# A change to a kernel

A Trainium2 kernel in raw Bass. Each change is traced through the code before it is run; then its result is given, and at the end why.

## The inputs

From the reference program:

~~~python
D_MODEL = 1024
BATCH = 1
SEQ = 512
DEPTH = 1
N_META = 16
BLOCK_Q = 128
RMS_EPS = 1e-6
FOX_HEADS = 8
FOX_HEAD_DIM = 64
FOX_WIDTH = FOX_HEADS * FOX_HEAD_DIM
FORGET_BIAS_INIT = 3.0
MLA_HEADS = 8
MLA_Q_RANK = 384
MLA_KV_RANK = 256
MLA_NOPE_DIM = 64
MLA_ROPE_DIM = 32
MLA_QK_DIM = MLA_NOPE_DIM + MLA_ROPE_DIM
MLA_V_DIM = 64
MLA_WIDTH = MLA_HEADS * MLA_V_DIM
ROPE_THETA = 10000.0
MIX_WIDTH = FOX_WIDTH + MLA_WIDTH
IN_SPLITS = [FOX_WIDTH, FOX_WIDTH, FOX_WIDTH, FOX_HEADS, MLA_Q_RANK, MLA_KV_RANK, MLA_ROPE_DIM]
IN_OFFSETS = [sum(IN_SPLITS[:i + 1]) for i in range(len(IN_SPLITS) - 1)]
IN_COLS = sum(IN_SPLITS)
N_GROUPS = 4
EXPERTS_PER_GROUP = 8
N_EXPERTS = N_GROUPS * EXPERTS_PER_GROUP
TOP_K = 2
D_EXPERT = 256
kernel_name = "hymba_fox_mla_hier_moe"
_drawn_inputs = setup_inputs
def setup_inputs(seed: int = 0) -> dict:
    key = jax.random.key(seed)
    ks = jax.random.split(key, 24)
    f32 = jnp.float32
    def nrm(k, shape, scale):
        return jax.random.normal(k, shape, f32) * scale
    def gain(k, shape):
        return 1.0 + 0.02 * jax.random.normal(k, shape, f32)
    return {
        "x": nrm(ks[0], (BATCH, SEQ, D_MODEL), 1.0),
        "meta_tokens": nrm(ks[1], (N_META, D_MODEL), 1.0),
        "g_attn": gain(ks[2], (DEPTH, D_MODEL)),
        "w_in": nrm(ks[3], (DEPTH, D_MODEL, IN_COLS), D_MODEL ** -0.5),
        "b_f": FORGET_BIAS_INIT + 0.1 * jax.random.normal(ks[4], (DEPTH, FOX_HEADS), f32),
        "g_fox_q": gain(ks[5], (DEPTH, FOX_HEAD_DIM)),
        "g_fox_k": gain(ks[6], (DEPTH, FOX_HEAD_DIM)),
        "g_q_lat": gain(ks[7], (DEPTH, MLA_Q_RANK)),
        "w_uq": nrm(ks[8], (DEPTH, MLA_Q_RANK, MLA_HEADS * MLA_QK_DIM), MLA_Q_RANK ** -0.5),
        "g_kv_lat": gain(ks[9], (DEPTH, MLA_KV_RANK)),
        "w_ukv": nrm(ks[10], (DEPTH, MLA_KV_RANK, MLA_HEADS * (MLA_NOPE_DIM + MLA_V_DIM)), MLA_KV_RANK ** -0.5),
        "g_mla_q": gain(ks[11], (DEPTH, MLA_QK_DIM)),
        "g_mla_k": gain(ks[12], (DEPTH, MLA_QK_DIM)),
        "g_fox_out": gain(ks[13], (DEPTH, FOX_WIDTH)),
        "g_mla_out": gain(ks[14], (DEPTH, MLA_WIDTH)),
        "w_o": nrm(ks[15], (DEPTH, MIX_WIDTH, D_MODEL), MIX_WIDTH ** -0.5),
        "g_ffn": gain(ks[16], (DEPTH, D_MODEL)),
        "w_group": nrm(ks[17], (DEPTH, D_MODEL, N_GROUPS), D_MODEL ** -0.5),
        "b_group": nrm(ks[18], (DEPTH, N_GROUPS), 0.01),
        "w_expert": nrm(ks[19], (DEPTH, D_MODEL, N_EXPERTS), D_MODEL ** -0.5),
        "b_expert": nrm(ks[20], (DEPTH, N_EXPERTS), 0.01),
        "w1": nrm(ks[21], (DEPTH, N_EXPERTS, D_MODEL, D_EXPERT), D_MODEL ** -0.5),
        "w3": nrm(ks[22], (DEPTH, N_EXPERTS, D_MODEL, D_EXPERT), D_MODEL ** -0.5),
        "w2": nrm(ks[23], (DEPTH, N_EXPERTS, D_EXPERT, D_MODEL), D_EXPERT ** -0.5),
    }
def setup_inputs(seed=0):
    import zlib
    import numpy as np
    out = dict(_drawn_inputs(seed))
    spreads = {}
    factors = {'g_fox_q': 2.904,
     'g_fox_k': 3.538,
     'g_q_lat': 3.333,
     'g_kv_lat': 2.785,
     'g_mla_q': 3.109,
     'g_mla_k': 3.626,
     'g_fox_out': 2.803,
     'g_mla_out': 3.446,
     'g_ffn': 3.317,
     'b_group': 6.445,
     'b_expert': 4.269}
    for name, (base, spread) in spreads.items():
        noise = np.random.default_rng([zlib.crc32(name.encode()), seed]).standard_normal(out[name].shape)
        drawn = base * np.exp(spread * noise) if base else spread * noise
        out[name] = __import__('jax').numpy.asarray(drawn.astype(out[name].dtype))
    for name, factor in factors.items():
        out[name] = (out[name] * factor).astype(out[name].dtype)
    return out
~~~

## The kernel

This version passes the check below. Parts that the changes do not touch are left out, as marked.

~~~python
from contextlib import ExitStack
import concourse.bass as bass
from concourse import mybir
F32 = mybir.dt.float32
BF16 = mybir.dt.bfloat16
I32 = mybir.dt.int32
U32 = mybir.dt.uint32
ALU = mybir.AluOpType
ACT = mybir.ActivationFunctionType
X = mybir.AxisListType.X
P = 128
EPS = 1e-6
NEG = -1e30
ARENA = 16512
D = 1024
SEQ = 512
META = 16
L = SEQ + META
NT = SEQ // P
MT = NT
TOKEN_TILES = [MT] + list(range(NT))
DK = D // P
H = 8
HD = 64
FOX = H * HD
FOX_AUG = HD + 2
QR = 384
KVR = 256
ROPE = 32
HALF = ROPE // 2
NOPE = 64
MQK = NOPE + ROPE
MLA = H * HD
QRK = QR // P
KVRK = KVR // P
QUP = H * MQK
KVUP = H * (NOPE + HD)
IN_COLS = 3 * FOX + H + QR + KVR + ROPE
NG = 4
EPG = 8
NE = NG * EPG
F = 256
FK = F // P
SLOTS = 64
RING = 4
ROUTE = NG + NE
BLOCKS = {
# ... lines 48 to 51 left out
    "ckv": (3 * FOX + H + QR, KVR + ROPE),
}
BLOCK_ORDER = ["ffcq", "v", "k", "q", "ckv"]
def rows(t):
# ... lines 56 to 61 stand in the diff
    steps = [("turn", ("x", t)) for t in TOKEN_TILES]
    for n, u in enumerate(units):
        steps.append(("project", u))
# ... lines 65 to 71 left out
def build(nc, a, out, slots=SLOTS):
# ... lines 73 to 84 left out
    UNITS = H * NT
    heads = [(ph, h, i) for ph in range(2) for h in range(H) for i in range(NT)]
    with ExitStack() as ctx:
        sem_names = {}
        def sem(name):
            sem_names[name] = ctx.enter_context(nc.semaphore(name))
            return sem_names[name]
        end = [ARENA]
        def place(name, shape, dt, offset):
            return nc.alloc_sbuf_tensor_at(name, shape, dt, offset=offset)
# ... lines 95 to 98 left out
        def new(name, shape, dt=F32):
            n = 1
            for s in shape[1:]:
                n *= s
            return place(name, shape, dt, region(n * (2 if dt == BF16 else 4)))
        SLOT = (2 * DK * F + FK * D) * 4
        ring = region(RING * SLOT)
        w13 = [place(f"w13_{s}", [P, 2, DK, F], F32, ring + s * SLOT) for s in range(RING)]
        w2s = [place(f"w2_{s}", [P, FK, D], F32, ring + s * SLOT + 2 * DK * F * 4) for s in range(RING)]
# ... lines 108 to 115 left out
        qT = place("qT", [MQK, H, SEQ], F32, r_qk)
        kT = place("kT", [MQK, H, L], F32, r_qk + H * SEQ * 4)
# ... lines 118 to 129 left out
        uT = place("uT", [P, DK, L], F32, r_u)
        o_all = place("o_all", [P, NT, D], F32, r_u)
        ysb = [place(f"ysb{b}", [slots, D], F32, r_u + 4096 * b) for b in range(2)]
        r_l = region((QRK * SEQ + KVRK * L) * 4)
        cqT = place("cqT", [P, QRK, SEQ], F32, r_l)
        ckvT = place("ckvT", [P, KVRK, L], F32, r_l + QRK * SEQ * 4)
        w_ob = place("w_ob", [P, DK - WO_A, D], F32, r_l)
        r_p = region(9344)
        xs = [place(f"xs{b}", [P, DK, P], F32, r_p + 4096 * b) for b in range(2)]
# ... lines 139 to 152 stand in the diff
        causal = new("causal", [P, P], BF16)
        identb = new("identb", [P, P], BF16)
        before = new("before", [P, P], BF16)
        onesb = new("onesb", [P, P], BF16)
        rope_cs = new("rope_cs", [P, NT + 1, ROPE])
        g_attn = new("g_attn_c", [P, DK])
        g_ffn = new("g_ffn_c", [P, DK])
        g_mix = new("g_mix_c", [P, DK])
        g_ql = new("g_ql_c", [P, QRK])
        g_kvl = new("g_kvl_c", [P, KVRK])
        gc_fox = [new("gc_foxq", [FOX_AUG, 1]), new("gc_foxk", [FOX_AUG, 1])]
        gc_mla = [new("gc_mlaq", [MQK, 1]), new("gc_mlak", [MQK, 1])]
        gr_q = new("gr_q", [P, ROPE])
        gr_k = new("gr_k", [P, ROPE])
        bf_b = new("bf_b", [P, H])
# ... lines 168 to 171 left out
        kr = new("kr", [P, NT + 1, ROPE])
        krr = new("krr", [P, NT + 1, ROPE])
        kr_ss = new("kr_ss", [P, NT + 1])
# ... lines 175 to 182 stand in the diff
        b_route = new("b_route", [P, ROUTE])
        lg = new("lg", [P, NG + 4 + NE])
# ... lines 185 to 187 left out
        ghot = new("ghot", [P, NG])
        gprod = new("gprod", [P, EPG, NG])
# ... lines 190 to 212 left out
        eps_c = new("eps_c", [P, 1])
        over = new("over", [P, 1], I32)
        assert end[0] <= 229344, end[0]
        ps = ctx.enter_context(nc.psum_tensor("ps", [P, 8, 512], F32))
        def pair(b, n):
            return ps[:, b:b + 2, :].rearrange("p a n -> p (a n)")[:, 0:n]
        u2_rows = nc.dram_tensor("u2_rows", [SEQ, D], F32).ap()
        table = nc.dram_tensor("table", [SEQ * NE, 1], I32).ap()
        MAIN = NE * slots
# ... lines 222 to 227 stand in the diff
        wup_in, wo_in, route_in = sem("wup_in"), sem("wo_in"), sem("route_in")
        act_step, dve_step, pool_step = sem("act_step"), sem("dve_step"), sem("pool_step")
# ... lines 230 to 237 left out
        scored, maxed, exped = sem("scored"), sem("maxed"), sem("exped")
        pm_turned, p_turned, pm_copied, p_copied = (sem("pm_turned"), sem("p_turned"), sem("pm_copied"),
                                                    sem("p_copied"))
        pv_done, sums_inv, o_done = sem("pv_done"), sem("sums_inv"), sem("o_done")
# ... lines 242 to 252 left out
        w13_in = [sem(f"w13_in{s}") for s in range(RING)]
        w2_in = [sem(f"w2_in{s}") for s in range(RING)]
        xg_in = [sem(f"xg_in{b}") for b in range(2)]
        waits_ended = sem("waits_ended")
        xt_done, xt_out, h13_done, silu_done, hT_made = (sem("xt_done"), sem("xt_out"), sem("h13_done"),
                                                         sem("silu_done"), sem("hT_made"))
        y_done, y_copied = sem("y_done"), sem("y_copied")
# ... lines 260 to 266 left out
        x_tiles = a["x"][0].rearrange("(t p) d -> t p d", p=P)
        w_in_v = a["w_in"][0].rearrange("(p k) n -> p k n", k=DK)
        w_o_v = a["w_o"][0].rearrange("(g p k) n -> g p k n", g=2, k=DK // 2)
        w1_v = a["w1"][0].rearrange("e (p k) f -> e p k f", k=DK)
        w3_v = a["w3"][0].rearrange("e (p k) f -> e p k f", k=DK)
        w2_v = a["w2"][0].rearrange("e (m p) n -> e p m n", p=P)
        y_main = y_rows[0:MAIN, :].rearrange("(e r) d -> e r d", r=slots)
        y_over = y_rows[MAIN:, :].rearrange("(e r) d -> e r d", r=REST)
        y_over_tiles = y_rows[MAIN:, :].rearrange("(n p) d -> n p d", p=P)
        table_by_rank = table.rearrange("(r e) o -> r (e o)", e=NE)
# ... lines 277 to 285 stand in the diff
                count[0] += 1
                instruction.then_inc(signal, 1)
# ... lines 288 to 297 left out
        def unit_emptied(eng, n):
            of_act = lambda u: u[0] == "v"
            if of_act(units[n]):
                eng.wait_ge(v_copied, sum(of_act(u) for u in units[:n + 1]))
# ... lines 302 to 312 stand in the diff
                sp.dma_start(w_in[:, :, c0:c0 + n], w_in_v[:, :, c0:c0 + n]).then_inc(win_in[b], 16)
            sp.dma_start(w_uq[:, :, :], a["w_uq"][0].rearrange("(p k) n -> p k n", k=QRK)).then_inc(wup_in, 16)
            sp.dma_start(w_ukv[:, :, :], a["w_ukv"][0].rearrange("(p k) n -> p k n", k=KVRK)).then_inc(wup_in, 16)
            with nc.allow_non_contiguous_dma("router weights, 36 columns"):
                sp.dma_start(w_route[:, :, 0:NG], a["w_group"][0].rearrange("(p k) n -> p k n", k=DK)
                             ).then_inc(route_in, 16)
                sp.dma_start(w_route[:, :, NG:], a["w_expert"][0].rearrange("(p k) n -> p k n", k=DK)
                             ).then_inc(route_in, 16)
            def load_expert(s, e):
                sp.dma_start(w13[s][:, 0, :, :], w1_v[e]).then_inc(w13_in[s], 16)
                sp.dma_start(w13[s][:, 1, :, :], w3_v[e]).then_inc(w13_in[s], 16)
                sp.dma_start(w2s[s][:, :, :], w2_v[e]).then_inc(w2_in[s], 16)
            sp.wait_ge(projected, len(units))
            load_expert(0, 0)
            load_expert(1, 1)
            sp.dma_start(w_oa[:, 0:4, :], w_o_v[0]).then_inc(wo_in, 16)
            sp.dma_start(w_oa[:, 4:6, :], w_o_v[1][:, 0:2, :]).then_inc(wo_in, 16)
            sp.wait_ge(up_done, NU)
            sp.dma_start(w_ob[:, :, :], w_o_v[1][:, 2:4, :]).then_inc(wo_in, 16)
# ... lines 332 to 341 stand in the diff
                sp.wait_ge(y_done, NE)
                with sp.Fori(0, NE) as e:
                    with sp.Fori(1, SEQ // slots) as c:
                        n = e * (SEQ // slots - 1) + c
                        sp.dma_start(w13[0][:, 0, :, :], w1_v[e]).then_inc(fb_w, 16)
                        sp.dma_start(w13[0][:, 1, :, :], w3_v[e]).then_inc(fb_w, 16)
                        sp.dma_start(w2s[0][:, :, :], w2_v[e]).then_inc(fb_w, 16)
                        sp.wait_ge(fb_stored, n * 16)
                        sp.sem_inc(waits_ended, 1)
            for t in range(NT):
                sp.wait_ge(out_made, t + 1)
                sp.dma_start(out_tiles[t], x[:, t, :]).then_inc(out_stored, 16)
            sp.wait_ge(out_stored, NT * 16)
        @block.gpsimd
        def _(pool):
# ... lines 357 to 363 stand in the diff
            step(pool.memset(causal[:, :], 0.0))
            pool.affine_select(out=causal[:, :], in_=causal[:, :], compare_op=ALU.is_ge, fill=NEG, base=0,
                               pattern=[[-1, P]], channel_multiplier=1).then_inc(masks_made, 1)
            step(pool.memset(tri[:, :], 1.0))
            pool.affine_select(out=tri[:, :], in_=tri[:, :], compare_op=ALU.is_ge, fill=0.0, base=0,
                               pattern=[[1, P]], channel_multiplier=-1).then_inc(masks_made, 1)
            step(pool.memset(before[:, :], 1.0))
            pool.affine_select(out=before[:, :], in_=before[:, :], compare_op=ALU.is_ge, fill=0.0, base=-1,
                               pattern=[[1, P]], channel_multiplier=-1).then_inc(masks_made, 1)
            pool.memset(ones[:, :], 1.0).then_inc(masks_made, 1)
            pool.memset(onesb[:, :], 1.0).then_inc(masks_made, 1)
            pool.iota(tok[:, :], pattern=[[P, NT]], base=0, channel_multiplier=1).then_inc(masks_made, 1)
            step(pool.iota(iota_i[:, :], pattern=[[1, NE]], base=0, channel_multiplier=0))
            pool.tensor_copy(iota_f[:, :], iota_i[:, :]).then_inc(masks_made, 1)
# ... lines 378 to 434 left out
            with pool.Else():
                fetch_outputs(y_rows[0:MAIN, :])
# ... lines 437 to 462 stand in the diff
                act.wait_ge(x_in[t], 16)
                if j >= 2:
                    act.wait_ge(turned, j - 1)
                step(act.activation(xs[j % 2][0:r, :, :].rearrange("p k n -> p (k n)"), src, ACT.Square,
                                    accum_out=ss[j % 2][0:r, 0:1]))
                act.activation(root[j % 2][0:r, 0:1], ss[j % 2][0:r, 0:1], ACT.Sqrt, scale=1.0 / D,
                               bias=eps_c[0:r, :]).then_inc(roots_made, 1)
            def empty_turn(u):
# ... lines 471 to 473 left out
                act.wait_ge(turned, n + 1)
                src = pair(4 + 2 * (n % 2), H * r)[0:FOX_AUG, :].rearrange("p (h c) -> p h c", h=H)
# ... lines 476 to 482 stand in the diff
                r = rows(t)
                bank = ps[0:r, n % 4, :]
                act.wait_ge(projected, n + 1)
                if b == "v":
                    act.activation(vals[0:r, t, :], bank, ACT.Copy).then_inc(v_copied, 1)
                elif b in ("k", "q"):
# ... lines 489 to 494 left out
                    act.activation(root[k % 2][0:r, :], ss[k % 2][0:r, :], ACT.Sqrt, scale=1.0 / HD,
                                   bias=eps_c[0:r, :]).then_inc(roots_made, 1)
                elif b == "ckv" or t != MT:
                    k = root_no[u]
                    w, c0 = (KVR, 0) if b == "ckv" else (QR, H)
                    if b == "ckv":
                        step(act.activation(junk[0:r, :], bank[:, KVR:KVR + ROPE], ACT.Square,
                                            accum_out=kr_ss[0:r, t:t + 1]))
                    step(act.activation(sq[k % 2][0:r, 0:w], bank[:, c0:c0 + w], ACT.Square,
                                        accum_out=ss[k % 2][0:r, 0:1]))
                    act.activation(root[k % 2][0:r, 0:1], ss[k % 2][0:r, 0:1], ACT.Sqrt, scale=1.0 / w,
                                   bias=eps_c[0:r, :]).then_inc(roots_made, 1)
                if u == ("ffcq", NT - 1):
# ... lines 508 to 510 left out
                    act.activation(ff_e[:, :, :], ff_e[:, :, :], ACT.Exp, scale=-1.0).then_inc(ff_exp, 1)
                    act.wait_ge(ff_exp, 1)
                    act.activation(ff_e[:, :, :], ff_e[:, :, :], ACT.Ln, bias=1.0).then_inc(ff_log, 1)
# ... lines 514 to 516 left out
                if by_act(u):
                    empty_turn(u)
# ... lines 519 to 545 stand in the diff
                r = rows(t)
# ... lines 547 to 553 stand in the diff
                b0 = 2 * (n % 2)
                act.wait_ge(up_done, n + 1)
                if n >= 2:
                    act.wait_ge(up_sums, n - 1)
                if kind == "kv":
                    kv = pair(b0, KVUP)[0:r, :].rearrange("p (h c) -> p h c", h=H)
                    act.activation(sq[n % 2][0:r, 0:H * NOPE].rearrange("p (h c) -> p h c", h=H),
                                   kv[:, :, 0:NOPE], ACT.Square).then_inc(up_squares, 1)
                    act.activation(vals[0:r, t, :].rearrange("p (h c) -> p h c", h=H), kv[:, :, NOPE:],
                                   ACT.Copy).then_inc(up_vals, 1)
                else:
                    act.activation(sq[n % 2][0:r, :].rearrange("p (j c) -> p j c", j=2),
                                   ps[0:r, b0:b0 + 2, 0:QUP // 2], ACT.Square).then_inc(up_squares, 1)
                act.wait_ge(up_sums, n + 1)
                act.activation(root[n % 2][0:r, :], ss[n % 2][0:r, :], ACT.Sqrt, scale=1.0 / MQK,
                               bias=eps_c[0:r, :]).then_inc(up_roots, 1)
# ... lines 570 to 591 left out
            def h_norm(i):
# ... lines 593 to 599 left out
                act.activation(root[i % 2][:, 2:3], ss[i % 2][:, 2:3], ACT.Sqrt, scale=1.0 / D,
                               bias=eps_c[:, :]).then_inc(h_roots, 1)
# ... lines 602 to 607 left out
            def route_exps(i):
                act.wait_ge(gmax_made, i + 1)
                act.activation(gexp[:, :], lg[:, 0:NG], ACT.Exp, bias=wt[:, 0:1],
                               accum_out=wt[:, 1:2]).then_inc(gexp_made, 1)
                act.wait_ge(gap_made, i + 1)
                act.activation(wt[:, 4:5], wt[:, 3:4], ACT.Exp).then_inc(gap_exp, 1)
            mix_norm(0)
            for i in range(NT):
                if i + 1 < NT:
                    mix_norm(i + 1)
                h_norm(i)
# ... lines 619 to 630 stand in the diff
                act.activation(ysb[b][:, :], pair(4 + 2 * b, D)[0:slots, :], ACT.Copy).then_inc(y_copied, 1)
# ... lines 632 to 641 stand in the diff
                for b in range(2):
                    act.wait_ge(y_stored[b], 16 * NE // 2)
                with act.Fori(0, NE) as e:
                    with act.Fori(1, SEQ // slots) as c:
                        n = e * (SEQ // slots - 1) + c
# ... lines 647 to 651 left out
                        act.activation(ysb[0][:, :], pair(4, D)[0:slots, :], ACT.Copy).then_inc(fb_y_out, 1)
# ... lines 653 to 656 left out
        def _(dve):
            step = stepper(dve, dve_step)
            dve.memset(eps_c[:, :], EPS).then_inc(eps_made, 1)
# ... lines 660 to 662 left out
            for j, t in enumerate(TOKEN_TILES):
                r = rows(t)
                src = (xm[:, :] if t == MT else x[:, t, :]).rearrange("p (n k) -> p k n", k=DK)
                dve.wait_ge(roots_made, j + 1)
                step(dve.reciprocal(rinv[j % 2][0:r, 0:1], root[j % 2][0:r, 0:1]))
# ... lines 668 to 674 stand in the diff
                    ins = dve.tensor_tensor(
                        uT[:, k0:k0 + DK // 2, cols(t)],
# ... lines 677 to 682 stand in the diff
            dve.memset(gc_mla[1][NOPE:MQK, :], 1.0)
            dve.memset(gc_fox[0][HD:FOX_AUG, :], 1.0)
            dve.memset(gc_fox[1][HD:FOX_AUG, :], 1.0).then_inc(vecs_made, 1)
            def empty_turn(u):
# ... lines 687 to 695 left out
                else:
                    dst, g, kk = (cqT, g_ql, QRK) if b == "ffcq" else (ckvT, g_kvl, KVRK)
# ... lines 698 to 700 left out
            for n, u in enumerate(units):
# ... lines 702 to 713 left out
                if u in stage_no:
# ... lines 715 to 736 left out
                    else:
                        kk, c0, w = (KVRK, 0, KVR) if b == "ckv" else (QRK, H, QR)
# ... lines 739 to 752 left out
                    empty_turn(units[n - 1])
            empty_turn(units[-1])
# ... lines 755 to 778 stand in the diff
                dve.tensor_tensor(tmp[1], a2, sin, ALU.mult)
                dve.tensor_tensor(tmp[2], a1, sin, ALU.mult)
# ... lines 781 to 786 stand in the diff
                        rope_cs[:, :, 0:HALF], rope_cs[:, :, HALF:], [krt[:, j, :, :] for j in range(4)]))
            for n, (kind, t) in enumerate(up_units):
                r = rows(t)
                b0 = 2 * (n % 2)
                st = st_mla[n % 2]
                dve.wait_ge(up_squares, n + 1)
                if kind == "kv":
# ... lines 794 to 908 left out
            def dve_turned(it, s, first):
# ... lines 910 to 912 left out
                if not first or s >= 2:
                    dve.wait_ge(h13_done, e - 1)
# ... lines 915 to 917 left out
            def dve_gate(it, s, first):
                e = it * RING + s
                b = s % 2
                dve.wait_ge(silu_done, e + 1)
                if not first or s >= 2:
                    dve.wait_ge(y_done, e - 1)
                dve.tensor_tensor(hT[b][:, :, :], sil[b][:, :, :],
# ... lines 925 to 936 stand in the diff
            with dve.Fori(1, NE // RING - 1) as it:
                for s in range(RING):
                    dve_expert(it, s)
            for s in range(RING):
                dve_expert(NE // RING - 1, s, last=True)
            tripped = dve.value_load(over[0:1, 0:1], min_val=0, max_val=1)
            with dve.If(tripped > 0):
# ... lines 944 to 950 left out
                dve.wait_ge(y_done, NE)
# ... lines 952 to 963 left out
            for t in range(NT):
                for k in range(2):
# ... lines 966 to 973 left out
                    if k == 1:
                        dve.wait_ge(out_made, t + 1)
# ... lines 976 to 982 stand in the diff
                r = rows(t)
                b0 = 4 + 2 * (n % 2)
# ... lines 985 to 990 stand in the diff
                        for s in earlier:
                            pe.matmul(dst, ones[0:rows(s), :], logf[0:rows(s), s, :], start=(s == MT), stop=False)
                        ins = pe.matmul(dst, tri[:, :], logf[:, t, :], start=not earlier, stop=True)
# ... lines 994 to 1015 left out
            def project(u):
                n = unit_no[u]
                b, t = u
                c0, w = BLOCKS[b]
# ... lines 1020 to 1025 left out
                for k in range(DK):
                    ins = pe.matmul(ps[0:rows(t), n % 4, 0:w], uT[:, k, cols(t)], w_in[:, k, c0:c0 + w],
# ... lines 1028 to 1030 left out
                turn(u) if what == "turn" else project(u)
            def attend(ph):
                g0 = ph * UNITS
# ... lines 1034 to 1066 stand in the diff
                    pe.wait_ge(p_copied, g + 1)
                    for c in range(i + 1):
# ... lines 1069 to 1074 stand in the diff
            pe.wait_ge(turn_act, sum(by_act(u) for u in turns))
            pe.wait_ge(turn_dve, sum(not by_act(u) for u in turns))
            attend(0)
            pe.wait_ge(wup_in, 32)
            pe.wait_ge(o_done, UNITS)
            pe.wait_ge(p_copied, UNITS)
            def turn_up(n):
                kind, t = up_units[n]
# ... lines 1083 to 1176 left out
            def first_products(bank, w, src):
                for j in range(2):
                    for m in range(FK):
                        dst = ps[:, bank, (j * FK + m) * slots:(j * FK + m + 1) * slots]
# ... lines 1181 to 1184 left out
            def second_product(bank, w, src):
                for q in range(2):
                    for m in range(FK):
                        ins = pe.matmul(ps[0:slots, bank + q, :], src[:, m, :], w[:, m, q * 512:(q + 1) * 512],
                                        start=(m == 0), stop=(m == FK - 1))
                return ins
            def turn_gathered(it, s, first):
                e = it * RING + s
                b = s % 2
                pe.wait_ge(xg_in[b], 16 * (RING // 2 * it + s // 2 + 1))
                if not first or s >= 2:
# ... lines 1196 to 1202 stand in the diff
                pe.wait_ge(w13_in[s], 32 * (it + 1))
# ... lines 1204 to 1228 stand in the diff
                with pe.Fori(0, NE) as e:
                    with pe.Fori(1, SEQ // slots) as c:
                        n = e * (SEQ // slots - 1) + c
# ... lines 1232 to 1236 left out
                        first_products(2, w13[0], xt[0]).then_inc(fb_h13, 1)
                        pe.wait_ge(fb_hT, n)
                        second_product(4, w2s[0], hT[0]).then_inc(fb_y, 1)
# ... lines 1240 to 1248 left out
def kernel(**inputs):
# ... lines 1250 to 1255 left out
    for name in _INS:
        v = _np.ascontiguousarray(inputs[name])
        arrays[f"in_{name}"] = v
        args[name] = nc.dram_tensor(f"in_{name}", v.shape, _mybir.dt.from_np(v.dtype), kind="ExternalInput").ap()
    arrays["in_rope"] = rope_table()
    args["rope"] = nc.dram_tensor("in_rope", arrays["in_rope"].shape, F32, kind="ExternalInput").ap()
# ... lines 1262 to 1265 left out
~~~

## The check

Each version is built for the chip and then run in the instruction-level simulator with its race detector on. The run must end, and the outputs must be finite and agree with the reference within bounds. A version can fail by a data race, a semaphore race, a deadlock, NaN or inf, wrong values, a read of memory that it has not written, or a refusal by the build. The simulator fills memory that was never written with NaN and refuses most reads of bytes that still belong to an earlier tile. The race detector takes semaphore waits and drains, with what follows from them, as order. Queue order serves between TensorE's matmuls and transposes, except in the row-tile case below; on another engine it does not order a compute instruction's write after an earlier compute instruction's read, whatever the distance. It also counts as data races, when nothing orders them, two engines on one PSUM bank and 32-partition quadrant, reads included; two matmuls from different row tiles of one tiling mode into one bank and quadrant; and two Pool instructions in which different Q7 cores both read or both write the same 16 partitions, the cores being counted from each operand's start partition. A wait on an engine's compute instruction covers its earlier compute instructions. Most reads of SBUF or PSUM bytes last written under another tensor's name are refused, padding included.

## Change 1, to the kernel above

~~~diff
--- before.py
+++ after.py
@@ -56,6 +56,8 @@
     return META if t == MT else P
 def cols(t):
     return slice(t * P, t * P + rows(t))
+def key_cols(t):
+    return slice(0, META) if t == MT else slice(META + t * P, META + (t + 1) * P)
 def projection_plan():
     units = [(b, t) for b in BLOCK_ORDER for t in TOKEN_TILES if not (b == "q" and t == MT)]
     turned = lambda u: u[0] in ("k", "q", "ckv") or (u[0] == "ffcq" and u[1] != MT)
@@ -139,14 +141,15 @@
         sq = [place(f"sq{b}", [P, QUP], F32, r_p + 3072 * b) for b in range(2)]
         rope_g = place("rope_g", [P, H, ROPE], F32, r_p + 6144)
         rope_t = place("rope_t", [P, 4, H, HALF], F32, r_p + 7168)
-        probs = [place(f"probs{b}", [P, L], F32, r_p + L * 4 * b) for b in range(2)]
-        pT = [place(f"pT{b}", [P, NT + 1, P], F32, r_p + 2 * L * 4 + (NT + 1) * P * 4 * b) for b in range(2)]
+        PROBS = 4
+        probs = [place(f"probs{b}", [P, L], F32, r_p + L * 4 * b) for b in range(PROBS)]
         r_s = region(2 * QUP * 4)
         st_fox = [place(f"st_fox{b}", [P, H, FOX_AUG], F32, r_s + QUP * 4 * b) for b in range(2)]
         st_lat = [place(f"st_lat{b}", [P, QRK, P], F32, r_s + QUP * 4 * b) for b in range(2)]
+        pT = [place(f"pT{b}", [P, NT + 1, P], F32, r_s + (NT + 1) * P * 4 * b) for b in range(2)]
         st_mla = [place(f"st_mla{b}", [P, H, MQK], F32, r_s + QUP * 4 * b) for b in range(2)]
-        krg = place("krg", [P, NT + 1, ROPE], F32, r_s)
-        krt = place("krt", [P, 4, NT + 1, HALF], F32, r_s + (NT + 1) * ROPE * 4)
+        krg = place("krg", [P, NT + 1, ROPE], F32, r_p + 6144)
+        krt = place("krt", [P, 4, NT + 1, HALF], F32, r_p + 6144 + (NT + 1) * ROPE * 4)
         ident = new("ident", [P, P])
         tri = new("tri", [P, P])
         ones = new("ones", [P, P])
@@ -175,8 +178,8 @@
         ss = [new(f"ss{b}", [P, H]) for b in range(2)]
         root = [new(f"root{b}", [P, H]) for b in range(2)]
         rinv = [new(f"rinv{b}", [P, H]) for b in range(2)]
-        nmax = [new(f"nmax{b}", [P, 1]) for b in range(2)]
-        psums = [new(f"psums{b}", [P, 1]) for b in range(2)]
+        nmax = [new(f"nmax{b}", [P, 1]) for b in range(PROBS)]
+        psums = [new(f"psums{b}", [P, 1]) for b in range(PROBS)]
         prinv = [new(f"prinv{b}", [P, 1]) for b in range(2)]
         junk = new("junk", [P, ROPE])
         w_route = new("w_route", [P, DK, ROUTE])
@@ -222,6 +225,7 @@
         REST = SEQ - slots
         y_rows = nc.dram_tensor("y_rows", [MAIN + NE * REST, D], F32).ap()
         consts_in, masks_made, vecs_made = sem("consts_in"), sem("masks_made"), sem("vecs_made")
+        ident_made, early_in, late_in = sem("ident_made"), sem("early_in"), sem("late_in")
         eps_made, dve_gf = sem("eps_made"), sem("dve_gf")
         x_in = [sem(f"x_in{t}") for t in range(NT + 1)]
         win_in = {b: sem(f"win_in_{b}") for b in BLOCK_ORDER}
@@ -277,9 +281,16 @@
         out_tiles = out[0].rearrange("(t p) d -> t p d", p=P)
         def wo_chunk(c):
             return w_oa[:, c, :] if c < WO_A else w_ob[:, c - WO_A, :]
-        def unit_cols(i):
-            n = P * (i + 1)
-            return SEQ - n, SEQ, L
+        AHEAD = 3
+        SINGLES = NT
+        def score_bank(g):
+            i = g % NT
+            return SINGLES if i == NT - 1 else (g // NT * (NT - 1) + i) % SINGLES
+        def bank_user_before(g):
+            return max((f for f in range(g) if score_bank(f) == score_bank(g)), default=-1)
+        def unit_scores(g):
+            return pair(score_bank(g), L)[:, 0:META + P * (g % NT + 1)] if g % NT == NT - 1 else \
+                ps[:, score_bank(g), 0:META + P * (g % NT + 1)]
         def stepper(eng, signal):
             count = [0]
             def step(instruction):
@@ -302,11 +313,13 @@
             else:
                 eng.wait_ge(unit_freed, sum(not of_act(u) for u in units[:n + 1]))
         block = ctx.enter_context(nc.Block())
-        CONSTS = 16
+        EARLY, LATE = 7, 8
         @block.sync
         def _(sp):
             sp.dma_start(xm[:, :], a["meta_tokens"]).then_inc(x_in[MT], 16)
-            for t in range(NT):
+            sp.dma_start(x[:, 0, :], x_tiles[0]).then_inc(x_in[0], 16)
+            sp.dma_start(g_attn[:, :], a["g_attn"][0].rearrange("(p k) -> p k", k=DK)).then_inc(consts_in, 16)
+            for t in range(1, NT):
                 sp.dma_start(x[:, t, :], x_tiles[t]).then_inc(x_in[t], 16)
             for b in BLOCK_ORDER:
                 c0, n = BLOCKS[b]
@@ -332,10 +345,27 @@
             load_expert(3, 3)
             sp.wait_ge(wo_done, NT)
             load_expert(2, 2)
-            with sp.Fori(1, NE // RING) as it:
+            def load_w13(it, s):
+                e = it * RING + s
+                sp.wait_ge(h13_done, e - RING + 1)
+                sp.dma_start(w13[s][:, 0, :, :], w1_v[e]).then_inc(w13_in[s], 16)
+                sp.dma_start(w13[s][:, 1, :, :], w3_v[e]).then_inc(w13_in[s], 16)
+            def load_w2(it, s):
+                e = it * RING + s
+                sp.wait_ge(y_done, e - RING + 1)
+                sp.dma_start(w2s[s][:, :, :], w2_v[e]).then_inc(w2_in[s], 16)
+            for s in range(RING):
+                load_w13(1, s)
+                if s >= 1:
+                    load_w2(1, s - 1)
+            with sp.Fori(2, NE // RING) as it:
                 for s in range(RING):
-                    sp.wait_ge(y_done, it * RING + (s - RING + 1))
-                    load_expert(s, it * RING + s)
+                    load_w13(it, s)
+                    if s >= 1:
+                        load_w2(it, s - 1)
+                    else:
+                        load_w2(it - 1, RING - 1)
+            load_w2(NE // RING - 1, RING - 1)
             sp.wait_ge(over_made, 1)
             tripped = sp.value_load(over[0:1, 0:1], min_val=0, max_val=1)
             with sp.If(tripped > 0):
@@ -357,7 +387,27 @@
             step = stepper(pool, pool_step)
             step(pool.memset(ident[:, :], 0.0))
             pool.affine_select(out=ident[:, :], in_=ident[:, :], compare_op=ALU.not_equal, fill=1.0, base=0,
-                               pattern=[[-1, P]], channel_multiplier=1).then_inc(masks_made, 1)
+                               pattern=[[-1, P]], channel_multiplier=1).then_inc(ident_made, 1)
+            with nc.allow_non_contiguous_dma("small vectors"):
+                def early(dst, src):
+                    pool.dma_start(dst, src).then_inc(early_in, 16)
+                def late_const(dst, src):
+                    pool.dma_start(dst, src).then_inc(late_in, 16)
+                early(bf_b[:, :], a["b_f"][0].partition_broadcast(P))
+                early(g_ql[:, :], a["g_q_lat"][0].rearrange("(p k) -> p k", k=QRK))
+                early(g_kvl[:, :], a["g_kv_lat"][0].rearrange("(p k) -> p k", k=KVRK))
+                early(gc_fox[0][0:HD, :], a["g_fox_q"][0].rearrange("(p o) -> p o", o=1))
+                early(gc_fox[1][0:HD, :], a["g_fox_k"][0].rearrange("(p o) -> p o", o=1))
+                early(gc_mla[0][0:NOPE, :], a["g_mla_q"][0][0:NOPE].rearrange("(p o) -> p o", o=1))
+                early(gc_mla[1][0:NOPE, :], a["g_mla_k"][0][0:NOPE].rearrange("(p o) -> p o", o=1))
+                late_const(gr_q[:, :], a["g_mla_q"][0][NOPE:MQK].partition_broadcast(P))
+                late_const(gr_k[:, :], a["g_mla_k"][0][NOPE:MQK].partition_broadcast(P))
+                late_const(g_mix[:, 0:DK // 2], a["g_fox_out"][0].rearrange("(p k) -> p k", k=DK // 2))
+                late_const(g_mix[:, DK // 2:], a["g_mla_out"][0].rearrange("(p k) -> p k", k=DK // 2))
+                late_const(g_ffn[:, :], a["g_ffn"][0].rearrange("(p k) -> p k", k=DK))
+                late_const(b_route[:, 0:NG], a["b_group"][0].partition_broadcast(P))
+                late_const(b_route[:, NG:], a["b_expert"][0].partition_broadcast(P))
+                late_const(rope_cs[:, :, :], a["rope"].rearrange("(t p) c -> p t c", p=P))
             step(pool.memset(identb[:, :], 0.0))
             pool.affine_select(out=identb[:, :], in_=identb[:, :], compare_op=ALU.not_equal, fill=1.0, base=0,
                                pattern=[[-1, P]], channel_multiplier=1).then_inc(masks_made, 1)
@@ -437,26 +487,8 @@
         @block.scalar
         def _(act):
             step = stepper(act, act_step)
-            with nc.allow_non_contiguous_dma("small vectors"):
-                def const(dst, src):
-                    act.dma_start(dst, src).then_inc(consts_in, 16)
-                const(g_attn[:, :], a["g_attn"][0].rearrange("(p k) -> p k", k=DK))
-                const(g_ql[:, :], a["g_q_lat"][0].rearrange("(p k) -> p k", k=QRK))
-                const(g_kvl[:, :], a["g_kv_lat"][0].rearrange("(p k) -> p k", k=KVRK))
-                const(bf_b[:, :], a["b_f"][0].partition_broadcast(P))
-                const(gc_fox[0][0:HD, :], a["g_fox_q"][0].rearrange("(p o) -> p o", o=1))
-                const(gc_fox[1][0:HD, :], a["g_fox_k"][0].rearrange("(p o) -> p o", o=1))
-                const(gc_mla[0][0:NOPE, :], a["g_mla_q"][0][0:NOPE].rearrange("(p o) -> p o", o=1))
-                const(gc_mla[1][0:NOPE, :], a["g_mla_k"][0][0:NOPE].rearrange("(p o) -> p o", o=1))
-                const(gr_q[:, :], a["g_mla_q"][0][NOPE:MQK].partition_broadcast(P))
-                const(gr_k[:, :], a["g_mla_k"][0][NOPE:MQK].partition_broadcast(P))
-                const(g_mix[:, 0:DK // 2], a["g_fox_out"][0].rearrange("(p k) -> p k", k=DK // 2))
-                const(g_mix[:, DK // 2:], a["g_mla_out"][0].rearrange("(p k) -> p k", k=DK // 2))
-                const(g_ffn[:, :], a["g_ffn"][0].rearrange("(p k) -> p k", k=DK))
-                const(b_route[:, 0:NG], a["b_group"][0].partition_broadcast(P))
-                const(b_route[:, NG:], a["b_expert"][0].partition_broadcast(P))
-                const(rope_cs[:, :, :], a["rope"].rearrange("(t p) c -> p t c", p=P))
             act.wait_ge(eps_made, 1)
+            act.activation(root[0][:, 0:1], eps_c[:, :], ACT.Sqrt)
             for j, t in enumerate(TOKEN_TILES):
                 r = rows(t)
                 src = xm[:, :] if t == MT else x[:, t, :]
@@ -476,7 +508,7 @@
                 if u == ("k", MT):
                     act.wait_ge(vecs_made, 1)
                 which = 0 if u[0] == "q" else 1
-                dst = (qT if u[0] == "q" else kT)[0:FOX_AUG, :, cols(t)]
+                dst = qT[0:FOX_AUG, :, cols(t)] if u[0] == "q" else kT[0:FOX_AUG, :, key_cols(t)]
                 act.activation(dst, src, ACT.Copy, scale=gc_fox[which][:, :]).then_inc(turn_act, 1)
             for n, u in enumerate(units):
                 b, t = u
@@ -519,27 +551,29 @@
             def attend(ph):
                 g0 = ph * UNITS
                 def exp(g):
-                    i = g % NT
-                    c0, _, c2 = unit_cols(i)
                     act.wait_ge(maxed, g + 1)
-                    act.activation(probs[g % 2][:, c0:c2], pair(2 * (g % 2), L)[:, c0:c2], ACT.Exp,
-                                   bias=nmax[g % 2][:, :], accum_out=psums[g % 2][:, :]).then_inc(exped, 1)
-                exp(g0)
-                exp(g0 + 1)
-                for g in range(g0, g0 + UNITS):
+                    act.activation(probs[g % PROBS][:, 0:META + P * (g % NT + 1)], unit_scores(g), ACT.Exp,
+                                   bias=nmax[g % PROBS][:, :], accum_out=psums[g % PROBS][:, :]).then_inc(exped, 1)
+                def copy_meta(g):
+                    act.wait_ge(pm_turned, g + 1)
+                    act.activation(pT[g % 2][0:META, NT, :], ps[0:META, score_bank(g), 0:P], ACT.Copy
+                                   ).then_inc(pm_copied, 1)
+                def output(g):
                     h, i = g % UNITS // NT, g % NT
-                    act.wait_ge(pm_turned, g + 1)
-                    if g >= 2:
-                        act.wait_ge(pv_done, g - 1)
-                    act.activation(pT[g % 2][0:META, NT, :], ps[0:META, 6 + g % 2, 0:P], ACT.Copy
-                                   ).then_inc(pm_copied, 1)
                     act.wait_ge(pv_done, g + 1)
                     act.wait_ge(sums_inv, g + 1)
                     c = ph * FOX + h * HD
-                    act.activation(o_all[:, i, c:c + HD], ps[:, 6 + g % 2, P:P + HD], ACT.Copy,
+                    act.activation(o_all[:, i, c:c + HD], ps[:, score_bank(g), P:P + HD], ACT.Copy,
                                    scale=prinv[g % 2][:, :]).then_inc(o_done, 1)
-                    if g + 2 < g0 + UNITS:
-                        exp(g + 2)
+                for g in range(g0, g0 + AHEAD):
+                    exp(g)
+                for g in range(g0, g0 + UNITS):
+                    copy_meta(g)
+                    if g > g0:
+                        output(g - 1)
+                    if g + AHEAD < g0 + UNITS:
+                        exp(g + AHEAD)
+                output(g0 + UNITS - 1)
             attend(0)
             def empty_up(n):
                 kind, t = up_units[n]
@@ -547,7 +581,7 @@
                 act.wait_ge(up_turned, n + 1)
                 src = pair(4 + 2 * (n % 2), H * r)[0:MQK, :].rearrange("p (h c) -> p h c", h=H)
                 which = 0 if kind == "uq" else 1
-                dst = (qT if kind == "uq" else kT)[:, :, cols(t)]
+                dst = qT[:, :, cols(t)] if kind == "uq" else kT[:, :, key_cols(t)]
                 act.activation(dst, src, ACT.Copy, scale=gc_mla[which][:, :]).then_inc(up_out, 1)
             for n, (kind, t) in enumerate(up_units):
                 r = rows(t)
@@ -619,12 +653,17 @@
                 if i >= 1:
                     route_exps(i - 1)
             route_exps(NT - 1)
-            def act_expert(it, s, first):
+            def silu(it, s, first=False):
                 e = it * RING + s
                 b = s % 2
                 act.wait_ge(h13_done, e + 1)
+                if not first or s >= 2:
+                    act.wait_ge(hT_made, e - 1)
                 act.activation(sil[b][:, :, :], ps[:, 2 + b, 0:FK * slots].rearrange("p (m n) -> p m n", m=FK),
                                ACT.Silu).then_inc(silu_done, 1)
+            def store_rows(it, s, first=False):
+                e = it * RING + s
+                b = s % 2
                 act.wait_ge(y_done, e + 1)
                 if not first or s >= 2:
                     act.wait_ge(y_stored[b], 16 * (RING // 2 * it + s // 2))
@@ -632,10 +671,17 @@
                 act.wait_ge(y_copied, e + 1)
                 act.dma_start(y_main[e, :, :], ysb[b][:, :]).then_inc(y_stored[b], 16)
             for s in range(RING):
-                act_expert(0, s, True)
+                silu(0, s, first=True)
+                if s >= 1:
+                    store_rows(0, s - 1, first=True)
             with act.Fori(1, NE // RING) as it:
                 for s in range(RING):
-                    act_expert(it, s, False)
+                    silu(it, s)
+                    if s >= 1:
+                        store_rows(it, s - 1)
+                    else:
+                        store_rows(it - 1, RING - 1)
+            store_rows(NE // RING - 1, RING - 1)
             act.wait_ge(over_made, 1)
             tripped = act.value_load(over[0:1, 0:1], min_val=0, max_val=1)
             with act.If(tripped > 0):
@@ -668,7 +714,7 @@
                 dve.tensor_scalar(xs[j % 2][0:r, :, :], src, rinv[j % 2][0:r, 0:1], None, ALU.mult
                                   ).then_inc(xs_made, 1)
                 if j == 0:
-                    dve.wait_ge(consts_in, CONSTS * 16)
+                    dve.wait_ge(consts_in, 16)
                 dve.wait_ge(turned, j + 1)
                 for q in range(2):
                     k0 = q * DK // 2
@@ -677,6 +723,7 @@
                         ps[:, 4 + 2 * (j % 2) + q, 0:DK // 2 * r].rearrange("p (k n) -> p k n", k=DK // 2),
                         g_attn[:, k0:k0 + DK // 2].unsqueeze(2).to_broadcast([P, DK // 2, r]), ALU.mult)
                 ins.then_inc(turn_dve, 1)
+            dve.wait_ge(early_in, EARLY * 16)
             dve.tensor_scalar(gc_fox[0][0:HD, :], gc_fox[0][0:HD, :], HD ** -0.5, None, ALU.mult)
             dve.tensor_scalar(gc_mla[0][0:NOPE, :], gc_mla[0][0:NOPE, :], MQK ** -0.5, None, ALU.mult)
             dve.memset(gc_mla[0][NOPE:MQK, :], MQK ** -0.5)
@@ -755,24 +802,21 @@
             def attend(ph):
                 g0 = ph * UNITS
                 def row_max(g):
-                    c0, _, c2 = unit_cols(g % NT)
                     dve.wait_ge(scored, g + 1)
-                    dve.tensor_reduce(nmax[g % 2][:, :], pair(2 * (g % 2), L)[:, c0:c2], X, ALU.max, negate=True
+                    dve.tensor_reduce(nmax[g % PROBS][:, :], unit_scores(g), X, ALU.max, negate=True
                                       ).then_inc(maxed, 1)
-                row_max(g0)
-                row_max(g0 + 1)
+                for g in range(g0, g0 + AHEAD):
+                    row_max(g)
                 for g in range(g0, g0 + UNITS):
                     n = P * (g % NT + 1)
                     dve.wait_ge(p_turned, g + 1)
-                    if g >= 2:
-                        dve.wait_ge(pv_done, g - 1)
                     dve.tensor_copy(pT[g % 2][:, 0:g % NT + 1, :].rearrange("p c n -> p (c n)"),
-                                    ps[:, 4 + g % 2, 0:n]).then_inc(p_copied, 1)
+                                    ps[:, 6 + g % 2, 0:n]).then_inc(p_copied, 1)
                     if g >= 2:
                         dve.wait_ge(o_done, g - 1)
-                    dve.reciprocal(prinv[g % 2][:, :], psums[g % 2][:, :]).then_inc(sums_inv, 1)
-                    if g + 2 < g0 + UNITS:
-                        row_max(g + 2)
+                    dve.reciprocal(prinv[g % 2][:, :], psums[g % PROBS][:, :]).then_inc(sums_inv, 1)
+                    if g + AHEAD < g0 + UNITS:
+                        row_max(g + AHEAD)
             attend(0)
             def rotate(dst1, dst2, a1, a2, cos, sin, tmp):
                 dve.tensor_tensor(tmp[0], a1, cos, ALU.mult)
@@ -781,6 +825,7 @@
                 step(dve.tensor_tensor(tmp[3], a2, cos, ALU.mult))
                 dve.tensor_tensor(dst1, tmp[0], tmp[1], ALU.subtract)
                 return dve.tensor_tensor(dst2, tmp[2], tmp[3], ALU.add)
+            dve.wait_ge(late_in, LATE * 16)
             step(dve.tensor_tensor(krg[:, :, :], kr[:, :, :], gr_k[:, :].unsqueeze(1).to_broadcast([P, NT + 1, ROPE]),
                                    ALU.mult))
             step(rotate(krr[:, :, 0:HALF], krr[:, :, HALF:], krg[:, :, 0:HALF], krg[:, :, HALF:],
@@ -925,12 +970,12 @@
                                   ps[:, 2 + b, FK * slots:2 * FK * slots].rearrange("p (m n) -> p m n", m=FK),
                                   ALU.mult).then_inc(hT_made, 1)
             def dve_expert(it, s, first=False, last=False):
+                dve_gate(it, s, first)
                 if not (last and s == RING - 1):
                     if s == RING - 1:
                         dve_turned(it + 1, 0, False)
                     else:
                         dve_turned(it, s + 1, first)
-                dve_gate(it, s, first)
             dve_turned(0, 0, True)
             for s in range(RING):
                 dve_expert(0, s, first=True)
@@ -976,7 +1021,7 @@
                         dve.sem_inc(yg_used, 1)
         @block.tensor
         def _(pe):
-            pe.wait_ge(masks_made, 9)
+            pe.wait_ge(ident_made, 1)
             def turn(u):
                 n = turn_no[u]
                 b, t = u
@@ -985,6 +1030,7 @@
                 turn_freed(pe, n)
                 if b == "cum":
                     pe.wait_ge(logf_made, 1)
+                    pe.wait_ge(masks_made, 8)
                     for t in TOKEN_TILES:
                         dst = ps[:, b0, t * H:(t + 1) * H]
                         earlier = [] if t == MT else [MT] + list(range(t))
@@ -1034,33 +1080,32 @@
                 depth = FOX_AUG if ph == 0 else MQK
                 def score(g):
                     h, i = g % UNITS // NT, g % NT
-                    c0, c1, c2 = unit_cols(i)
-                    b0 = 2 * (g % 2)
+                    b0, n = score_bank(g), META + P * (i + 1)
                     q = qT[0:depth, h, i * P:(i + 1) * P]
-                    if g >= 2:
-                        pe.wait_ge(exped, g - 1)
-                    pe.matmul(ps[:, b0, c0:c1], q, kT[0:depth, h, 0:c1 - c0], start=True, stop=False)
-                    pe.matmul(ps[:, b0, c1 - P:c1], identb[:, :], causal[:, :], start=False, stop=True)
-                    pe.matmul(ps[:, b0 + 1, 0:META], q, kT[0:depth, h, SEQ:L], start=True, stop=True
-                              ).then_inc(scored, 1)
-                score(g0)
-                score(g0 + 1)
-                for g in range(g0, g0 + UNITS):
-                    h, i = g % UNITS // NT, g % NT
-                    c0, c1, c2 = unit_cols(i)
+                    if bank_user_before(g) >= g0:
+                        pe.wait_ge(o_done, bank_user_before(g) + 1)
+                    for c0 in range(0, n, 512):
+                        c1 = min(n, c0 + 512)
+                        m0 = max(c0, n - P)
+                        pe.matmul(ps[:, b0 + c0 // 512, 0:c1 - c0], q, kT[0:depth, h, c0:c1], start=True,
+                                  stop=False)
+                        ins = pe.matmul(ps[:, b0 + c0 // 512, m0 - c0:c1 - c0], identb[:, :],
+                                        causal[:, m0 - (n - P):c1 - (n - P)], start=False, stop=True)
+                    ins.then_inc(scored, 1)
+                def turn_probs(g):
                     pe.wait_ge(exped, g + 1)
                     if g >= 2:
-                        pe.wait_ge(o_done, g - 1)
                         pe.wait_ge(p_copied, g - 1)
-                    pe.transpose(ps[0:META, 6 + g % 2, 0:P], probs[g % 2][:, c1:c2], ident[:, :]
+                    pr = probs[g % PROBS]
+                    pe.transpose(ps[0:META, score_bank(g), 0:P], pr[:, 0:META], ident[:, :]
                                  ).then_inc(pm_turned, 1)
-                    for c in range(i + 1):
-                        ins = pe.transpose(ps[:, 4 + g % 2, c * P:(c + 1) * P],
-                                           probs[g % 2][:, c0 + c * P:c0 + (c + 1) * P], ident[:, :])
+                    for c in range(g % NT + 1):
+                        ins = pe.transpose(ps[:, 6 + g % 2, c * P:(c + 1) * P],
+                                           pr[:, META + c * P:META + (c + 1) * P], ident[:, :])
                     ins.then_inc(p_turned, 1)
-                    if g + 2 < g0 + UNITS:
-                        score(g + 2)
-                    dst = ps[:, 6 + g % 2, P:P + HD]
+                def apply(g):
+                    h, i = g % UNITS // NT, g % NT
+                    dst = ps[:, score_bank(g), P:P + HD]
                     pe.wait_ge(pm_copied, g + 1)
                     pe.matmul(dst, pT[g % 2][0:META, NT, :], vals[0:META, NT, h * HD:(h + 1) * HD],
                               start=True, stop=False)
@@ -1069,6 +1114,15 @@
                         ins = pe.matmul(dst, pT[g % 2][:, c, :], vals[:, c, h * HD:(h + 1) * HD],
                                         start=False, stop=(c == i))
                     ins.then_inc(pv_done, 1)
+                for g in range(g0, g0 + AHEAD):
+                    score(g)
+                for g in range(g0, g0 + UNITS):
+                    turn_probs(g)
+                    if g > g0:
+                        apply(g - 1)
+                    if g + AHEAD < g0 + UNITS:
+                        score(g + AHEAD)
+                apply(g0 + UNITS - 1)
             for n in range(len(units) - 4, len(units)):
                 unit_emptied(pe, n)
             pe.wait_ge(v_copied, len(TOKEN_TILES))
@@ -1196,7 +1250,7 @@
                     pe.wait_ge(xt_out, e - 1)
                 pe.sem_inc(waits_ended, 1)
                 turn_rows(b, xg[b]).then_inc(xt_done, 1)
-            def expert(it, s, first=False, last=False):
+            def expand(it, s, first=False):
                 e = it * RING + s
                 b = s % 2
                 pe.wait_ge(xt_out, e + 1)
@@ -1204,25 +1258,34 @@
                 if not first or s >= 2:
                     pe.wait_ge(hT_made, e - 1)
                 first_products(2 + b, w13[s], xt[b]).then_inc(h13_done, 1)
-                if not (last and s == RING - 1):
-                    if s == RING - 1:
-                        turn_gathered(it + 1, 0, False)
-                    else:
-                        turn_gathered(it, s + 1, first)
+            def contract(it, s, first=False):
+                e = it * RING + s
+                b = s % 2
                 pe.wait_ge(hT_made, e + 1)
                 pe.wait_ge(w2_in[s], 16 * (it + 1))
                 if not first or s >= 2:
                     pe.wait_ge(y_copied, e - 1)
                 second_product(4 + 2 * b, w2s[s], hT[b]).then_inc(y_done, 1)
+            def pe_expert(it, s, first=False, last=False):
+                expand(it, s, first)
+                if s < RING - 1:
+                    turn_gathered(it, s + 1, first)
+                elif not last:
+                    turn_gathered(it + 1, 0, False)
+                if s >= 1:
+                    contract(it, s - 1, first)
+                elif not first:
+                    contract(it - 1, RING - 1)
             pe.wait_ge(over_made, 1)
             turn_gathered(0, 0, True)
             for s in range(RING):
-                expert(0, s, first=True)
+                pe_expert(0, s, first=True)
             with pe.Fori(1, NE // RING - 1) as it:
                 for s in range(RING):
-                    expert(it, s)
+                    pe_expert(it, s)
             for s in range(RING):
-                expert(NE // RING - 1, s, last=True)
+                pe_expert(NE // RING - 1, s, last=True)
+            contract(NE // RING - 1, RING - 1)
             tripped = pe.value_load(over[0:1, 0:1], min_val=0, max_val=1)
             with pe.If(tripped > 0):
                 pe.wait_ge(y_copied, NE)
~~~

### Trace

1. Hunks in diff order.
   - `key_cols` puts the meta keys at columns 0:16 of kT.
   - Four `probs` fill r_p, `pT` moves to r_s, `krg`/`krt` move to r_p+6144.
   - `nmax`/`psums` become four. New semaphores are `ident_made`, `early_in` and `late_in`.
   - `score_bank` assigns banks 0-3 and the pair 4-5.
   - SP loads g_attn itself and splits expert loads into `load_w13` and `load_w2`.
   - Pool issues the constants.
   - ACT gains a dummy Sqrt; its attend order, `silu` and `store_rows` change.
   - DVE waits, row_max and gate order change.
   - PE gets score/turn_probs/apply and expand/contract.

2. Bytes. `probs` takes 4 x 528 x 4 = 8448 of r_p's 9344. `pT` takes 2 x 2560 = 5120 of r_s's 6144. `krt` ends at 6144+640+1280 = 8064. All fit. The new `nmax`/`psums` tiles add four small regions; the total cannot be formed from the printed lines.

3. Does `krg` overwrite live `probs[2]`/`probs[3]`? DVE writes it after attend(0), whose last trip waited `p_turned` 32. That covers every PE transpose reading probs, and PE had waited `exped`. `sq` ends at r_p+6144, just short of it. `rope_g` later overwrites krg, but `step(rotate(...))` waits on the final add and so covers krg's earlier readers. Closed.

4. Does `pT` collide with the staging tiles? Writers wait `p_turned`/`pm_turned`, which PE issues after the turns that read st_fox and st_lat. Afterwards st_mla is written past `dve.wait_ge(up_squares, n + 1)`; ACT makes that after output(31), which waited `pv_done` 32. So no pT read remains.

5. The removed `pv_done` waits before writing pT: who protects apply(g-2)? PE runs turn_probs(g-1), apply(g-2), score(g+2), turn_probs(g). A wait on `pm_turned` or `p_turned` at g+1 therefore covers apply(g-2), because a wait on an engine's compute instruction covers its earlier compute instructions. Both removals are sound.

6. Rings of four. exp(g+3) overwrites probs and psums of g-1. ACT has waited `pm_turned` g+1, past all transposes of g-1, and in output(g-1) `sums_inv` g, past DVE's read of psums. row_max(g+3) overwrites nmax of g-1; `p_turned` g+1 implies `exped` g+1. prinv[g%2] keeps `o_done` g-1. The first trip of phase 1 follows output(31), so it is covered too.

7. Banks by hand. g=0,1,2 use 0,1,2; g=3 uses 4-5; g=4 uses 3; g=5 uses 0; g=6 uses 1; g=7 uses 4-5. score(5) waits `o_done` 1, score(7) waits `o_done` 4. A previous user is always at least four units back, so score(g+3) needs at most output(g-1). ACT runs that before exp(g+3). Transposes use 6+g%2 under `p_copied` g-1. Does anything else touch a unit's bank? The meta transpose waits `exped`, apply waits `pm_copied`, output waits `pv_done`: one engine at a time. The Trainium skill warns of collisions per bank and quadrant even for reads; row_max and exp are ordered by `maxed`.

8. Phase 1 starts on banks 0,1,2, a subset of the former first 0-3. Banks 4-7 are touched only after `exped` 33, when ACT has passed its up_out copies. Between the phases PE waits `o_done` and `p_copied` at UNITS. Lines after attend(1) are left out.

9. Accumulation. For i=3, n=528: bank 4 gets columns 0:512 with start, then the mask at 400:512 from causal 0:112; bank 5 gets 0:16 with start, then mask 112:128. For i=0, n=144 the mask is at 16:144. The Trainium skill's PSUM page says a first matmul clears bits over its bank and quadrants; no second group is open in a bank then, as apply starts after the scores are dead. The mask columns agree with key_cols: tile i begins at 16+128i. Both ACT writers of kT use key_cols.

10. Deadlock in attend? PE score(g+3) needs output(g-1), which needs apply(g-1), issued before it, and `sums_inv` g, made in DVE's trip g-1. That trip's row_max(g+2) needs score(g+2), from PE's trip g-1. The last trips skip scoring and finish with apply and output of the last unit. No cycle.

11. Constants. early: bf_b, g_ql, g_kvl, two gc_fox, two gc_mla = 7. late: gr_q, gr_k, two g_mix, g_ffn, two b_route, rope_cs = 8. With g_attn that is the old 16. DVE waits full totals, 112 and 128, before scaling gc_fox and before krg. Readers of bf_b and g_ql come after the early wait; readers of g_mix and g_ffn are left out, but rope and norms come after DVE's late wait through up. masks_made counts identb, causal, tri, before, ones, onesb, tok, iota_f = 8, matching PE's new wait in "cum"; any waiter in omitted lines cannot be checked.

12. Dummy Sqrt writes root[0] without a signal, and j=0 writes root[0] again. Is that write after write unordered? `step(act.activation(xs...Square` between them waits on ACT's later instruction, which covers the dummy. eps_c is read after `eps_made`. Closed.

13. Experts on PE: expand(e), turn(e+1), contract(e-1). At e=4: expand waits `hT_made` 3, turn waits `xt_out` 4, contract(3) waits `hT_made` 4 and `y_copied` 2. DVE now gates e before turning e+1: gate(4) needs `silu_done` 5 and `y_done` 3, the latter from contract(2) issued before expand(4). ACT silu(4) waits `hT_made` 3, protecting sil from gate(2). store(3) waits `y_stored[1]` 16, the one store of expert 1. Expand(5) needs turned(5), after gate(4), whose inputs all precede it. No cycle.

14. Loads. load_w13(1,0) waits `h13_done` 1; load_w2(1,0) waits `y_done` 1. At it=2,s=0: `h13_done` 5 and, for w2 of expert 7, `y_done` 4, both reached in PE's turn of expert 4. The last load_w2 is expert 31 at `y_done` 28. Each slot's full count 32(it+1) or 16(it+1) is met before the next load is allowed. contract(7,3) and store_rows(7,3) end the chains.

15. Forecast. Every aliasing and removed wait closes. The riskiest new access is the pT write without `pv_done`, closed by `dve.wait_ge(p_turned, g + 1)` and PE order. What remains is an omitted line, such as another masks_made waiter or the space assertion. A pass is expected.

Verdict before the run: it passes the check (chance of passing: 84 in 100).

### Result

The version passed the check.

## Why change 1 passed

A near version failed with a data race:

~~~text
RaceCondition: Single-core race (core 0)
WRITE(krg_108) without proper synchronization with prior op READ(pT0_104) which is PE instruction #638, but this WRITE is only synchronized with PE instructions through #636.
Prior Instruction I-3675 :  PE Matmult wait:S[p_copied]>=31 out=[dt.float32@ps_set+1664:[[4096, 128], [1, 64]]] in=[dt.float32@vals_76_set+448:[[2560, 128], [1, 64]], dt.float32@pT0_104_set:[[640, 128], [1, 128]]] start_tensor_calc=False stop_tensor_calc=False tile_size=(128, 128) tile_position=(0, 0) 
[cut]
~~~

From that version to this one:

~~~diff
--- before.py
+++ after.py
@@ -149,6 +149,6 @@
         pT = [place(f"pT{b}", [P, NT + 1, P], F32, r_s + (NT + 1) * P * 4 * b) for b in range(2)]
         st_mla = [place(f"st_mla{b}", [P, H, MQK], F32, r_s + QUP * 4 * b) for b in range(2)]
-        krg = place("krg", [P, NT + 1, ROPE], F32, r_s)
-        krt = place("krt", [P, 4, NT + 1, HALF], F32, r_s + (NT + 1) * ROPE * 4)
+        krg = place("krg", [P, NT + 1, ROPE], F32, r_p + 6144)
+        krt = place("krt", [P, 4, NT + 1, HALF], F32, r_p + 6144 + (NT + 1) * ROPE * 4)
         ident = new("ident", [P, P])
         tri = new("tri", [P, P])
~~~

The easiest place to break was the new home of `krg`. After attend(0) DVE's last PE wait is `dve.wait_ge(p_turned, g + 1)` at g=31; its `o_done` wait there is only 30. PE issues turn_probs(31), then apply(30), then apply(31), so `p_turned` 32 covers the transposes that read `probs`, but neither apply.

In the near version `krg` stood at `r_s`, the start of `pT[0]`. The message names apply(30): `wait:S[p_copied]>=31` gives g=30, and 1664 = 3*512+128 is bank 3 at column P, matching score_bank(30)=3. The write is synchronized "only" through #636, likely the last transpose of turn_probs(31), while the read is #638.

With `krg = place("krg", [P, NT + 1, ROPE], F32, r_p + 6144)` the bytes 6144 to 8064, `krt` included, lie over `probs[2]` (4224 to 6336) and `probs[3]` (6336 to 8448). Their PE readers are exactly what `p_turned` 32 covers. `st_mla` still shares `r_s`, but follows `dve.wait_ge(up_squares, n + 1)`, which ACT reaches after output(31) waited `pv_done` 32.

The deciding rule, a write must be ordered after every earlier read of its bytes, comes from the message; the check's terms add that a wait on an engine's compute instruction covers its earlier compute instructions, and here apply(30) and apply(31) come later than the one waited on.

On a chip. No chip run of this version is shown, and a pass in the simulator leaves that open.

The trace in hindsight. The forecast was right. Step 3 decided it: `p_turned` 32 covers every transpose that reads probs, so `krg` may sit there. Step 4 separately closed the tiles left over `pT` through `up_squares`. The trace did not remark that the same wait would miss apply(30) and apply(31) for a tile over `pT`, which the near run shows, and step 15 named the `pT` write as riskiest instead. Left-out lines carry part of step 3 (the `rope_g` writes), step 8 (the lines between the phases), step 11 (other readers of the constants and `masks_made`) and step 12 (the wait inside `step`). The pass settles for the simulator the doubts of step 15: another `masks_made` waiter and the space assertion.

To carry over. When a software-pipelined loop defers its last reads past the instruction another engine waits on, check each buffer aliased over the loop's tiles: its first write needs a wait that covers the deferred reader, or must lie over tiles whose last reader the existing wait covers.
